# Two-layer transformer block with five attention branches and gated merging

A Trainium2 kernel in raw Bass, and a series of changes to it. Each change is traced through the code, then its result is given.

The kernel runs `DEPTH` = 2 layers, and in each layer PE, ACT and DVE walk the same list `PLAN`, each executing its own share of each step. PE forms projections in the PSUM banks `G`, scores in `S`, transposes in `TP` and attention results in `O`; ACT copies and exponentiates, DVE normalizes, joins and gates, GPSIMD helps with the norms, and SP issues loads. Each engine counts its increments in `Tally` objects, and `at(layer, key)` turns a step's name into the semaphore value to wait for. PE reuses a PSUM bank through `claim`, which waits for the reader recorded in `freed` under the bank's name. `PLACES` and `spread` place the attention, index and norm steps between the matmul groups listed by `ORDER`.

## The inputs

The reference program's inputs, by name, type and shape:

~~~text
x: float32 [1, 512, 1024]
mem: float32 [1, 256, 1024]
ln0_g: float32 [1024]
ln0_b: float32 [1024]
w_in: float32 [2, 1024, 9672]
mla_q_norm: float32 [2, 256]
w_uq: float32 [2, 256, 384]
mla_kv_norm: float32 [2, 128]
w_ukv: float32 [2, 128, 512]
diff_lam: float32 [2, 4, 32]
diff_norm: float32 [2, 64]
w_mem_kv: float32 [2, 1024, 512]
w_branch: float32 [2, 5, 256, 1024]
w_out: float32 [2, 1024, 1024]
ln_g: float32 [2, 1024]
ln_b: float32 [2, 1024]
~~~

## The kernel

This version passes the check below. Parts that the changes do not touch are left out, as marked.

~~~python
from contextlib import ExitStack
import numpy as np
import concourse.bass as bass
from concourse import mybir
F32 = mybir.dt.float32
F32R = mybir.dt.float32r
ALU = mybir.AluOpType
ACT = mybir.ActivationFunctionType
AX = mybir.AxisListType
P = 128
D = 1024
T = 512
DEPTH = 2
NT = T // P
KD = D // P
MEM = 256
NH = 4
HD = 64
BW = NH * HD
N_BRANCH = 5
IH, ID = 8, 32
TOPK = min(256, T // 4)
ROUNDS = TOPK // 8
QL, KVL = 256, 128
MR = 32
ROPE_THETA = 500000.0
ALPHA = (2 * DEPTH) ** 0.25
LN_EPS = 1e-5
RMS_EPS = 1e-6
MASKED = -1.0e30
TAKEN = -3.0e38
NAMES = [("a_q", BW), ("a_k", BW), ("a_v", BW), ("i_q", IH * ID), ("i_k", ID), ("i_w", IH),
         ("b_q", BW), ("b_k", BW), ("b_v", BW), ("c_q", BW), ("c_k", BW), ("c_v", BW),
         ("d_cq", QL), ("d_ckv", KVL), ("d_kr", MR), ("e_q", BW), ("z", N_BRANCH * BW), ("g", N_BRANCH * D)]
OFF = {}
# ... lines 36 to 39 left out
IN_WIDTH = _at
BRANCH = {b: i for i, b in enumerate("ABCDE")}
SCALE = {"A": HD ** -0.5, "B": HD ** -0.5, "C": (HD // 2) ** -0.5, "D": (HD + MR) ** -0.5, "E": HD ** -0.5}
UNITS = NT * NH
CHUNKS = {
# ... lines 45 to 53 left out
        CHUNKS[f"g{_b}{_c}"] = [(OFF["g"] + BRANCH[_b] * D + _c * 512, 512)]
WIDTH = {c: sum(w for _, w in r) for c, r in CHUNKS.items()}
WIDTH["O0"] = WIDTH["O1"] = 512
WIDTH["DU"] = 640
ORDER = ["IX", "E", "A1", "A0", "B1", "B0", "gE0", "gE1", "gB0", "gB1", "C0", "C1", "gA0", "gA1",
         "D0", "D1", "DU", "gC0", "gC1", "gD0", "gD1", "O0", "O1"]
LAG_T, LAG_V = 2, 3
def prep_steps(b, j):
    if b == "D":
        return [("qt", b, j), ("ev", b, j)]
    return ([("qt", b, j // 2)] if j % 2 == 0 else []) + [("ev", b, j)]
def att_steps(b):
    out = [] if b == "E" else [[x] for j in range(2) for x in prep_steps(b, j)]
    for i in range(UNITS + LAG_V):
        out.append([("V", b, i - LAG_V)] if i >= LAG_V else [])
        if 0 <= i - LAG_T < UNITS:
            out[-1].append(("T", b, i - LAG_T))
        out.append([("S", b, i)] if i < UNITS else [])
        if b != "E" and i in (4, 8):
            out[-1] += prep_steps(b, 1 + i // 4)
    return out
def diff_steps():
    out = [[x] for j in range(2) for x in prep_steps("C", j)]
    for i in range(UNITS + 5):
        first, second, third = [], [], []
        if i < UNITS:
            first.append(("S", "C", 2 * i))
            second.append(("S", "C", 2 * i + 1))
        if 0 <= i - 1 < UNITS:
            second.insert(0, ("W", i - 1))
            third.append(("T", "C", i - 1))
        if 0 <= i - 2 < UNITS:
            third.insert(0, ("V", "C", i - 2))
        if i in (4, 8):
            third += prep_steps("C", 1 + i // 4)
        out += [first, second, third]
    return [x for x in out if x]
PLACES = [
    ("top of tile 1", ("A1", 0, 1), ("A0", 1, 1), 0.0),
    ("index scores", ("E", 1, 0), ("A0", 1, 1), 0.0),
    ("index transposes", ("IX", 3, 2), ("E", 1, 1), 0.0),
    ("top of tile 2", ("A0", 2, 2), ("B1", 3, 3), 0.0),
    ("zero halves", ("A0", 3, 0), ("A0", 3, 0), 0.0),
    ("E queries", ("E", 3, 3), ("A1", 0, 1), 0.0),
    ("E attention", ("A1", 0, 2), ("A0", 3, 3), 0.0),
    ("E out", ("B1", 0, 1), ("B1", 1, 1), 0.0),
    ("top of tile 3", ("B0", 2, 1), ("gE1", 2, 3), 0.0),
    ("B attention", ("gE0", 0, 0), ("gE1", 3, 2), 0.0),
    ("B out", ("gE1", 3, 4), ("gB0", 0, 1), 0.0),
    ("norm gains", ("gB0", 1, 0), ("gB0", 1, 0), 0.0),
    ("A attention", ("gB0", 0, 1), ("gB1", 3, 2), 0.0),
    ("A out", ("gB1", 3, 4), ("C0", 0, 3), 0.0),
    ("lambda", ("gB1", 3, 3), ("C0", 0, 2), 0.0),
    ("C attention", ("gA0", 0, 0), ("D0", 2, 3), 0.0),
    ("D norms", ("D0", 3, 1), ("D1", 0, 2), 0.0),
    ("roots and C norms", ("D1", 1, 0), ("D1", 2, 3), 0.0),
    ("D latents", ("D1", 1, 1), ("D1", 3, 1), 0.0),
    ("C out", ("gC0", 0, 0), ("gC0", 0, 2), 0.0),
    ("D attention", ("gC0", 0, 1), ("gC1", 3, 2), 0.0),
    ("D out", ("gC1", 3, 4), ("gD0", 0, 1), 0.0),
]
def units(c):
    return 1 if c == "DU" else 4
WEIGHTS = [(c, u) for c in ORDER for u in range(units(c))]
def parts(c):
    return 5 if c[0] == "g" else 4
def size(c):
    return 10 * P if c[0] == "g" else 2 * WIDTH[c]
def plan():
    groups = []
    for c in ORDER:
# ... lines 125 to 132 left out
    def spread(steps, first, last, bend=0.0):
        a, b = at[first], at[last]
        for i, s in enumerate(steps):
            x = i / len(steps)
            extra[a + int((b - a + 1) * ((1 - bend) * x + bend * x * x) + 1e-6)].extend(s)
# ... lines 138 to 143 left out
    def tiles(*kind):
        return [[kind + (t,)] for t in range(NT)]
# ... lines 146 to 172 left out
PLAN = plan()
def loads():
    out = []
    for c in ORDER:
        if c == "gB1":
            out.append(("prm", 0))
        out += [(c, u) for u in range(units(c))]
    return out
LOADS = loads()
NRAW, NW = 3, 3
UNIT = 10 * P
assert len(LOADS) % NRAW == 0
C_ID, C_MASK = 0, P
C_ROPE = C_MASK + T
R64, R32, RM = 0, 32, 48
ROPE_W = 48 + 2 * MR
C_LAM = C_ROPE + NT * ROPE_W
C_EPS = C_LAM + 2 * DEPTH
C_RE = C_EPS + 2
C_N = C_RE + 1
# ... lines 193 to 214 left out
    def __init__(self, sem, known):
        self.sem, self.n, self.base, self.known = sem, 0, 0, known
    def step(self, key, by=1):
        self.n += by
        self.known.setdefault(key, self.n - self.base if key[0] != "first" else self.n)
        return by
    def layer(self, layer):
        if layer == 1:
            self.known.setdefault("per_layer", self.n - self.base)
        if layer == 0:
            self.known["ahead"] = self.n
        self.base = self.n
    def at(self, layer, key):
        if key[0] == "first":
            return self.known.get(key, 1)
        return self.known.get("ahead", 0) + layer * self.known.get("per_layer", 0) + self.known.get(key, 1)
def build(nc, known, x, mem, ln0_g, ln0_b, w_in, mla_q_norm, w_uq, mla_kv_norm, w_ukv, diff_lam,
          diff_norm, w_mem_kv, w_branch, w_out, ln_g, ln_b, consts, out):
    with ExitStack() as ctx:
        def sb(name, shape, dt=F32):
            return ctx.enter_context(nc.sbuf_tensor(name, shape, dt))
        def tally(name):
            return Tally(ctx.enter_context(nc.semaphore(name)), known.setdefault(name, {}))
        X = sb("residual", [P, NT, D])
        XTH = sb("stationary_head", [P, KD, T], F32R)
        XTL = sb("stationary_rest", [P, KD, T], F32R)
        M = sb("merged", [P, NT, D])
        MK_RAW = M[:].rearrange("p t d -> p (t d)").rearrange("p (s k n) -> p s k n", s=2, k=4)
        MT = M[:].rearrange("p t d -> p (t d)").rearrange("p (b n) -> p b n", b=KD)
        RAW = sb("raw_weights", [P, NRAW, UNIT])
        WH = sb("weights_head", [P, NW, UNIT], F32R)
        WL = sb("weights_rest", [P, NW, UNIT], F32R)
        ST0 = sb("staged_features", [P, NT, 512])
        ST1 = sb("staged_features_2", [P, NT, 512])
        MEMT = ST1[:].rearrange("p t n -> p (t n)").rearrange("p (k n) -> p k n", k=KD)
        VZ = sb("values_and_gates", [P, 2, NT, 512])
        KC = sb("mla_keys", [P, NT, NH, HD + MR])
        TL = sb("score_operands", [P, 9, T], F32R)
        KLZ = sb("key_rests", [P, 2, T], F32R)
        YTH = sb("branch_out_T_head", [P, 2, T], F32R)
        YTL = sb("branch_out_T_rest", [P, 2, T], F32R)
        IX_STAGE = M[:, :, 0:(IH + 1) * 3 * ID].rearrange("p t (h r c) -> p t h r c", h=IH + 1, r=3)
        IX_Q = [None, YTH, YTL, KLZ]
        IX_K = TL[:, 8, :]
        SM = sb("probabilities", [P, 2, T])
        PT = sb("probabilities_T", [P, T])
        TH = sb("activated", [P, 2, 512])
        SC_W = [0, 0, 2 * P, 5 * P]
        SC = sb("index_scores", [P, 9 * P])
        IW = sb("index_weights", [P, NT, IH])
        LN_IN = VZ[:, 0, :, :].rearrange("p t n -> p (t n)")
        MEM_IN = VZ[:, 1, :, :].rearrange("p t n -> p (t n)").rearrange("p (t d) -> p t d", t=2)
        MV = sb("memory_values", [P, 2, BW])
        PRM_N = QL + KVL + HD + 4 * ID
        PRM = sb("layer_norms", [P, PRM_N])
        CN = sb("consts_sb", [P, C_N])
        JNK = KC[:, 0].rearrange("p h c -> p (h c)")[:, 0:QL]
        DS = sb("vector_scratch", [P, 512])
        DF = sb("diff_out", [P, BW])
        MAPS = [SM[:, 0, :], SM[:, 1, :], SC[:, 0:T], SC[:, T:2 * T]]
        CF = sb("map_factors", [P, 4])
        NMX = sb("negated_maxima", [P, 4])
        RS = sb("row_sums", [P, 2, 8])
        RI = sb("reciprocals", [P, 8])
        DEV = sb("deviations", [P, NT])
        MS = sb("mla_norm_sums", [P, NT, 4])
        CS = sb("diff_norm_sums", [P, 2, NH, NT])
        BNS = sb("half_tile_stats", [P, NT, 12])
        BN = sb("norm_stats", [P, 16])
        LAM = sb("lambdas", [P, 8])
        DN = PRM[:, QL + KVL:QL + KVL + HD]
        TOP = sb("top_eight", [P, 8])
        SPILL = nc.dram_tensor("memory_T_kept", (P, KD * MEM), F32, kind="Internal").ap()
        G = [ctx.enter_context(nc.psum_tensor(f"product{i}", [P, 512], F32)) for i in range(NT)]
        U = ctx.enter_context(nc.psum_tensor("branch_product", [P, 512], F32))
        S = ctx.enter_context(nc.psum_tensor("scores", [P, 512], F32))
        TP = ctx.enter_context(nc.psum_tensor("transposed", [P, 512], F32))
        O = ctx.enter_context(nc.psum_tensor("context", [P, 512], F32))
# ... lines 293 to 334 left out
        def new_layer(mine, layer):
            for c in mine:
                c.layer(layer)
        ident = CN[:, C_ID:C_ID + P]
        def mask(w):
            return CN[:, C_MASK + T - w:C_MASK + T]
        def rope(t, off, half):
            at = C_ROPE + t * ROPE_W + off
            return CN[:, at:at + 2 * half], CN[:, at + 2 * half:at + 3 * half], CN[:, at + 3 * half:at + 4 * half]
        def raw_slot(item):
            return LOADS.index(item) % NRAW
        def w_slot(L, item):
            return (L * len(WEIGHTS) + WEIGHTS.index(item)) % NW
# ... lines 348 to 360 left out
        def unit(b, u):
            j, t = divmod(u, NT)
            return t, j, MEM if b == "E" else (t + 1) * P
        def score_unit(b, u):
            return unit(b, u // 2 if b == "C" else u)
        def staged(b):
            return ST0 if b in "AD" else ST1
        def rows(j):
            r = HD * (j % 2)
            return slice(r, r + HD), slice(HD - r, 2 * HD - r)
        def probs(b, u):
            return MAPS[u % 4] if b == "C" else MAPS[u % 2]
        def y_bank(k):
            return ("TP", TP) if k == 0 else ("U", U)
        def l_bank(t):
            return ("TP", TP) if t % 2 == 0 else ("U", U)
        def prep_source(b, j):
            if b == "E":
                return TP, None, 0
            if b == "C":
                return G[2], G[3], HD * (j % 2)
            return G[2], G[3], 0 if b == "D" else HD * (j % 2)
        def vz(b):
            return 0 if b in "AC" else 1
        def before(key_step):
            same = [s for s in PLAN if s[0] == key_step[0]]
            i = same.index(key_step)
            return same[i - 1] if i else None
        block = ctx.enter_context(nc.Block())
        @block.sync
        def _(sp):
            def load_x(t):
                sp.dma_start(X[:, t, :], x[0, t * P:(t + 1) * P, :]).then_inc(x_in[t].sem, x_in[t].step(("first", t), 16))
            def load_mk(L, kh):
                sp.dma_start(MK_RAW[:, kh], w_mem_kv[L, kh * 512:(kh + 1) * 512, :].rearrange(
                    "(k p) n -> p k n", p=P)).then_inc(mk_in[kh].sem, mk_in[kh].step(("mk",), 16))
# ... lines 397 to 409 left out
            for L in range(DEPTH):
# ... lines 411 to 466 left out
                if L + 1 < DEPTH:
                    new_layer(mk_in, L + 1)
                    sp.wait_ge(rest.sem, rest.at(L, ("m", KD - 1)))
                    for kh in range(2):
                        load_mk(L + 1, kh)
# ... lines 472 to 480 left out
            def offset(L, t, key, b):
                pool.wait_ge(gained.sem, gained.at(L, key))
                nc.gpsimd.tensor_tensor(X[:, t, :], X[:, t, :], b, ALU.add).then_inc(normed.sem, normed.step(key))
# ... lines 484 to 503 left out
        def _(pe):
            freed = {}
            def claim(bank):
                if bank in freed:
                    c, L, key = freed.pop(bank)
                    pe.wait_ge(c.sem, c.at(L, key))
            def product3(dst, sh, sl, mh, ml, start, stop):
                nc.tensor.matmul(dst, sh, mh, start=start, stop=False)
                nc.tensor.matmul(dst, sh, ml, start=False, stop=False)
                return nc.tensor.matmul(dst, sl, mh, start=False, stop=stop)
# ... lines 514 to 522 left out
                        freed[f"G{j}"] = (moved, 0, ("first", j))
            for L in range(DEPTH):
                new_layer([gemm, u_done, s_done, t_done, v_done, m_done], L)
                for step in PLAN:
                    kind = step[0]
                    if kind == "grp":
                        _, c, u, t = step
                        w, sw = WIDTH[c], w_slot(L, (c, u))
                        if t == 0:
                            pe.wait_ge(lo_done.sem, lo_done.at(L, (c, u)))
                        if c == "DU":
                            (na, a), (nb, b) = (("S", S), ("O", O)) if t % 2 == 0 else (("U", U), ("TP", TP))
                            claim(nb)
                            claim(na)
                            pe.wait_ge(rest.sem, rest.at(L, ("cj", t)))
                            n = slice(t * P, (t + 1) * P)
                            for k in range(2):
                                cols = slice(k * 384, (k + 1) * 384)
                                product3(a[:, 0:384], TL[:, k, n], TL[:, 3 + k, n], WH[:, sw, cols], WL[:, sw, cols], k == 0, k == 1)
                            product3(b[:], TL[:, 2, n], TL[:, 5, n], WH[:, sw, 768:1280], WL[:, sw, 768:1280],
                                     True, True).then_inc(m_done.sem, m_done.step(("du", t)))
                            freed[na] = (copied, L, ("dq", t))
                            freed[nb] = (copied, L, ("dk", t))
                            continue
                        if c[0] == "g":
# ... lines 548 to 557 left out
                            else:
                                claim("U")
                                if u == 0:
                                    pe.wait_ge(rest.sem, rest.at(L, ("y", c[1], 1)))
                                for k in range(2):
                                    last = product3(U[:], wh[:, 8 + k, :], wl[:, 8 + k, :], YTH[:, k, :], YTL[:, k, :],
# ... lines 564 to 569 left out
                        if c == ORDER[0] and u == 0:
                            pe.wait_ge(rest.sem, rest.at(L, ("x", t, 1)))
                        if c == "O0" and t == 0:
                            pe.wait_ge(rest.sem, rest.at(L, ("m", 2 * u + 1)))
                        wh, wl = (buf[:, sw, 0:2 * w].rearrange("p (k n) -> p k n", k=2) for buf in (WH, WL))
                        n = slice(t * P, (t + 1) * P)
# ... lines 576 to 603 left out
                            for j in range(2):
                                nc.tensor.matmul(banks[j][1][:, 0:MEM], MK_RAW[:, kh, k, j * P:(j + 1) * P], MEMT[:, kk, :],
                                                 start=kk == 0, stop=kk == KD - 1)
                            for j in range(2):
                                last = nc.tensor.matmul(banks[2 + j][1][:, 0:BW], MEMT[:, kk, j * P:(j + 1) * P],
                                                        MK_RAW[:, kh, k, BW:2 * BW], start=kk == 0, stop=kk == KD - 1)
                        last.then_inc(m_done.sem, m_done.step(step))
                        for j, (name, _) in enumerate(banks):
                            freed[name] = (rest, L, ("ek", j)) if j < 2 else (copied, L, ("mkv", j))
                    elif kind == "xj":
                        _, t, j = step
                        name, bank = ("TP", TP) if j == 0 else ("O", O)
                        claim(name)
                        if L == 0 and t == NT - 1:
                            pe.wait_ge(gained.sem, gained.at(0, ("first", "last")))
                        elif L == 0:
                            pe.wait_ge(normed.sem, normed.at(0, ("first", t)))
                        elif t == NT - 1:
                            pe.wait_ge(gained.sem, gained.at(L - 1, ("last",)))
                        else:
                            pe.wait_ge(normed.sem, normed.at(L - 1, ("t", t)))
                        for i in range(4):
                            k = 4 * j + i
                            last = nc.tensor.transpose(bank[:, i * P:(i + 1) * P], X[:, t, k * P:(k + 1) * P], ident)
                        last.then_inc(t_done.sem, t_done.step(step))
                        freed[name] = (rest, L, ("x", t, j))
                    elif kind == "yj":
                        _, b, k = step
                        name, bank = y_bank(k)
                        claim(name)
                        pe.wait_ge(final.sem, final.at(L, (b, 2 * k + 1)))
                        for t in range(NT):
                            last = nc.tensor.transpose(bank[:, t * P:(t + 1) * P],
                                                       VZ[:, vz(b), t, BW + k * P:BW + (k + 1) * P], ident)
                        last.then_inc(t_done.sem, t_done.step(step))
                        freed[name] = (rest, L, ("y", b, k))
                    elif kind == "ixj":
                        t = step[1]
                        pe.wait_ge(roped.sem, roped.at(L, ("IX", t)))
                        for g, (name, bank) in enumerate((("TP", TP), ("S", S))):
                            if t == 0:
# ... lines 645 to 655 left out
                    elif kind == "cj":
                        t = step[1]
                        name, bank = l_bank(t)
                        claim(name)
                        pe.wait_ge(gated.sem, gated.at(L, ("D0", t)))
                        for i in range(3):
                            last = nc.tensor.transpose(bank[:, i * P:(i + 1) * P], ST0[:, t, i * P:(i + 1) * P], ident)
# ... lines 663 to 697 left out
                    elif kind == "S":
# ... lines 699 to 701 left out
                        if t == 0:
                            pe.wait_ge(rest.sem, rest.at(L, ("ev", b, j)))
                            if b == "E" and u == 0:
                                pe.wait_ge(rest.sem, rest.at(L, ("ek", 1)))
                                pe.wait_ge(copied.sem, copied.at(L, ("mkv", 3)))
                        q = slice(t * P, (t + 1) * P)
# ... lines 708 to 727 left out
                            pe.wait_ge(joined.sem, joined.at(L, ("W", u)))
                        else:
                            pe.wait_ge(exped.sem, exped.at(L, (b, u)))
                        src = probs(b, 2 * u if b == "C" else u)
                        for i in range(w // P):
                            last = nc.tensor.transpose(TP[:, i * P:(i + 1) * P], src[:, i * P:(i + 1) * P], ident)
                        last.then_inc(t_done.sem, t_done.step(step))
                        freed["TP"] = (moved, L, step)
                    elif kind == "V":
                        _, b, u = step
                        t, j, w = unit(b, u)
                        if t == 0:
                            claim("O")
                            if b == "D":
                                pe.wait_ge(copied.sem, copied.at(L, ("dk", NT - 1)))
                            elif b != "E":
                                pe.wait_ge(copied.sem, copied.at(L, (b + "1", NT - 1)))
                        pe.wait_ge(moved.sem, moved.at(L, ("T", b, u)))
                        for i in range(w // P):
                            v = MV[:, i, j * HD:(j + 1) * HD] if b == "E" else VZ[:, vz(b), i, j * HD:(j + 1) * HD]
                            last = nc.tensor.matmul(O[:, 0:BW][:, t * HD:(t + 1) * HD], PT[:, i * P:(i + 1) * P], v,
                                                    start=i == 0, stop=i == w // P - 1)
                        last.then_inc(v_done.sem, v_done.step((b, u)))
                        if t == NT - 1:
                            freed["O"] = (summed, L, (b, j))
        @block.scalar
        def _(act):
            th_n = [0]
            th_users = []
            def th_slot(L, key):
                n = th_n[0]
                if n >= 2:
                    Lo, ko = th_users[n - 2]
                    act.wait_ge(used.sem, used.at(Lo, ko))
                th_n[0] += 1
                th_users.append((L, key))
                return n % 2
            def copy(dst, src, scale=1.0):
                return nc.scalar.activation(dst, src, ACT.Copy, scale=scale)
            def chain(ins):
                ins.then_inc(a_chain.sem, a_chain.step(("n",)))
                act.wait_ge(a_chain.sem, a_chain.n)
            def normalize(L, t, key):
                act.wait_ge(summed.sem, summed.at(L, key + ("scale",)))
                nc.scalar.activation(X[:, t, :], X[:, t, :], ACT.Identity, bias=BN[:, 4 * t + 3:4 * t + 4],
                                     scale=BN[:, 4 * t + 2:4 * t + 3]).then_inc(scaled.sem, scaled.step(key))
# ... lines 774 to 784 left out
            for L in range(DEPTH):
                new_layer([head, act_out, copied, exped, moved, rooted, scaled, squared, a_chain], L)
                for step in PLAN:
# ... lines 788 to 797 left out
                    elif step == ("mkv", 1):
# ... lines 799 to 802 left out
                        for j in range(2):
                            copy(MV[:, j, :], (U, S)[j][:, 0:BW]).then_inc(copied.sem, copied.step(("mkv", 2 + j)))
                    elif kind == "mj":
                        b = step[1]
# ... lines 807 to 873 left out
                    elif kind == "lam":
                        act.wait_ge(summed.sem, summed.at(L, ("lam",)))
                        nc.scalar.activation(LAM[:, 2:4], LAM[:, 0:2], ACT.Exp).then_inc(rooted.sem, rooted.step(("lam",)))
                    elif kind == "R":
                        act.wait_ge(squared.sem, squared.at(L, ("D0", NT - 1)))
                        nc.scalar.activation(MS[:, :, 2:4], MS[:, :, 0:2], ACT.Sqrt,
                                             bias=CN[:, C_RE:C_RE + 1]).then_inc(rooted.sem, rooted.step(("D0",)))
                        act.wait_ge(summed.sem, summed.at(L, ("Cn", NH - 1)))
                        nc.scalar.activation(CS[:, 1], CS[:, 0], ACT.Sqrt, scale=1.0 / HD,
                                             bias=CN[:, C_RE:C_RE + 1]).then_inc(rooted.sem, rooted.step(("C",)))
                    elif kind == "grp":
# ... lines 885 to 887 left out
                        if c == "DU":
                            act.wait_ge(m_done.sem, m_done.at(L, ("du", t)))
                            act.wait_ge(inverted.sem, inverted.at(L, ("D0",)))
                            a, b = (S, O) if t % 2 == 0 else (U, TP)
                            copy(ST0[:, t, 0:384], a[:, 0:384], MS[:, t, 2:3]).then_inc(copied.sem, copied.step(("dq", t)))
                            kv = b[:].rearrange("p (h c) -> p h c", h=NH)
                            copy(VZ[:, 1, t, 0:BW].rearrange("p (h c) -> p h c", h=NH), kv[:, :, HD:2 * HD], MS[:, t, 3:4]).then_inc(copied.sem, copied.step(("dv", t)))
                            copy(KC[:, t, :, 0:HD], kv[:, :, 0:HD], MS[:, t, 3:4]).then_inc(copied.sem, copied.step(("dk", t)))
                        elif c in ("A0", "B0", "C0"):
# ... lines 897 to 904 left out
                        elif c in ("E", "A1", "B1", "C1", "D1"):
                            s = th_slot(L, (c, t))
                            act.wait_ge(gemm.sem, gemm.at(L, (c, 3, t)))
                            z0 = 0 if c == "D1" else BW
                            nc.scalar.activation(TH[:, s, 0:BW], G[t][:, z0:z0 + BW], ACT.Tanh, scale=0.5).then_inc(act_out.sem, act_out.step((c, t)))
                            if c != "D1":
                                copy(VZ[:, vz(c[0]), t, 0:BW], G[t][:, 0:BW]).then_inc(copied.sem, copied.step((c, t)))
# ... lines 912 to 930 left out
        def _(dve):
            th_n = [0]
            latest = []
            def note(tally, key):
                latest[:] = [tally, tally.n + 1]
                return tally.step(key)
            def settle():
                if latest:
                    dve.wait_ge(latest[0].sem, latest[1])
            def go(ins):
                ins.then_inc(v_chain.sem, v_chain.step(("n",)))
            def chain(ins):
                ins.then_inc(v_chain.sem, v_chain.step(("n",)))
                dve.wait_ge(v_chain.sem, v_chain.n)
# ... lines 945 to 960 left out
            def half_stats(t, j):
                return nc.vector.bn_stats(BNS[:, t, 6 * j:6 * j + 6], X[:, t, j * 512:(j + 1) * 512])
            def stats(t, key):
                chain(half_stats(t, 1))
                nc.vector.bn_aggr(BN[:, 4 * t:4 * t + 2], BNS[:, t, :]).then_inc(summed.sem, note(summed, key))
            def scale(L, t, root_key, key):
                dve.wait_ge(rooted.sem, rooted.at(L, root_key))
                chain(nc.vector.reciprocal(BN[:, 4 * t + 2:4 * t + 3], DEV[:, t:t + 1]))
                nc.vector.scalar_tensor_tensor(out=BN[:, 4 * t + 3:4 * t + 4], in0=BN[:, 4 * t:4 * t + 1], scalar=-1.0,
                                               in1=BN[:, 4 * t + 2:4 * t + 3], op0=ALU.mult,
                                               op1=ALU.mult).then_inc(summed.sem, note(summed, key + ("scale",)))
            def gain(L, t, key, g):
                dve.wait_ge(scaled.sem, scaled.at(L, key))
                nc.vector.tensor_tensor(X[:, t, :], X[:, t, :], g, ALU.mult).then_inc(gained.sem, note(gained, key))
# ... lines 975 to 988 left out
            for L in range(DEPTH):
                new_layer([masked, joined, topped, inverted, used, gated, roped, final, rest, summed, residual, gained, v_chain], L)
                for step in PLAN:
# ... lines 992 to 1006 left out
                    elif kind == "mj":
                        b = step[1]
                        dve.wait_ge(moved.sem, moved.at(L, step))
                        nc.vector.tensor_tensor(XTL[:, b, :], MT[:, b, :], XTH[:, b, :].bitcast(F32),
                                                ALU.subtract).then_inc(rest.sem, note(rest, ("m", b)))
                    elif kind == "xj":
                        _, t, j = step
# ... lines 1014 to 1016 left out
                        nc.vector.tensor_tensor(XTL[:, 4 * j:4 * j + 4, q], bank[:].rearrange("p (k n) -> p k n", k=4),
                                                XTH[:, 4 * j:4 * j + 4, q].bitcast(F32), ALU.subtract).then_inc(rest.sem, note(rest, ("x", t, j)))
                    elif kind == "yj":
                        _, b, k = step
                        dve.wait_ge(moved.sem, moved.at(L, step))
                        nc.vector.tensor_tensor(YTL[:, k, :], y_bank(k)[1][:], YTH[:, k, :].bitcast(F32),
                                                ALU.subtract).then_inc(rest.sem, note(rest, ("y", b, k)))
                    elif kind == "cj":
                        t = step[1]
                        n = slice(t * P, (t + 1) * P)
                        dve.wait_ge(moved.sem, moved.at(L, step))
                        nc.vector.tensor_tensor(TL[:, 3:6, n], l_bank(t)[1][:, 0:3 * P].rearrange("p (k n) -> p k n", k=3),
                                                TL[:, 0:3, n].bitcast(F32), ALU.subtract).then_inc(rest.sem, note(rest, step))
                    elif step == ("mkv", 1):
                        for j in range(NH):
                            r, o = rows(j)
                            go(nc.vector.memset(TL[o, j, MEM:2 * MEM].bitcast(F32), 0.0))
                        for j in range(NH):
# ... lines 1035 to 1041 left out
                            else:
                                ins.then_inc(rest.sem, note(rest, ("ek", j // 2)))
                    elif kind == "kz":
                        dve.wait_ge(s_done.sem, s_done.at(L, ("I", NT - 1, IH - 1)))
                        for j in range(2):
                            go(nc.vector.memset(KLZ[rows(j)[1], j, :].bitcast(F32), 0.0))
                    elif kind == "ev":
# ... lines 1049 to 1069 left out
                        else:
# ... lines 1071 to 1074 left out
                            if b != "E":
# ... lines 1076 to 1078 left out
                                ins = nc.vector.tensor_tensor(KLZ[r, j % 2, :], ks[r, :], TL[r, slot + 1, :].bitcast(F32), ALU.subtract)
                        ins.then_inc(rest.sem, note(rest, step))
                    elif kind == "I":
                        _, t, h = step
# ... lines 1083 to 1086 left out
                        if h == 0:
                            nc.vector.tensor_scalar(dst, TH[:, s, 0:w], IW[:, t, h:h + 1], 0.0, ALU.mult, ALU.add).then_inc(used.sem, note(used, step))
                        else:
                            dve.wait_ge(used.sem, used.at(L, ("I", t, h - 1)))
                            nc.vector.scalar_tensor_tensor(out=dst, in0=TH[:, s, 0:w], scalar=IW[:, t, h:h + 1], in1=dst,
                                                           op0=ALU.mult, op1=ALU.add).then_inc(used.sem, note(used, step))
                        if h == IH - 1:
                            dve.wait_ge(used.sem, used.at(L, step))
                            chain(nc.vector.tensor_tensor(dst[:, t * P:w], dst[:, t * P:w], mask(P), ALU.add))
                    elif kind in ("top", "take"):
                        _, t, r = step
                        dst = SC[:, SC_W[t]:SC_W[t] + (t + 1) * P]
                        if kind == "take":
                            dve.wait_ge(topped.sem, topped.at(L, ("top", t, r)))
                            ins = nc.vector.match_replace(dst, TOP[:], dst, TAKEN)
                        else:
# ... lines 1103 to 1123 left out
                    elif kind == "V":
# ... lines 1125 to 1133 left out
                        if b != "C":
                            dve.wait_ge(used.sem, used.at(L, (b + "1" if b != "E" else b, NT - 1)))
                            chain(nc.vector.reciprocal(RI[:, 0:4], RS[:, j % 2, 0:4]))
                            nc.vector.tensor_tensor(scratch, o, RI[:, 0:4].unsqueeze(2).to_broadcast([P, NT, HD]),
                                                    ALU.mult).then_inc(summed.sem, note(summed, (b, j)))
                            settle()
                            nc.vector.scalar_tensor_tensor(out=z, in0=scratch, scalar=0.5, in1=z, op0=ALU.mult,
                                                           op1=ALU.mult).then_inc(final.sem, note(final, (b, j)))
                        else:
                            first_sums = RS[:, j % 2, :].rearrange("p (t c) -> p t c", c=2)[:, :, 0]
                            d4 = DF[:].rearrange("p (t c) -> p t c", t=NT)
                            chain(nc.vector.reciprocal(RI[:, 0:4], first_sums))
                            nc.vector.tensor_tensor(d4, o, RI[:, 0:4].unsqueeze(2).to_broadcast([P, NT, HD]),
                                                    ALU.mult).then_inc(summed.sem, note(summed, ("C", j)))
                            dve.wait_ge(summed.sem, summed.at(L, ("C", j)))
                            go(nc.vector.tensor_tensor(scratch, d4, d4, ALU.mult))
                            chain(nc.vector.tensor_tensor(z, z, d4, ALU.mult))
                            nc.vector.tensor_tensor(z, z, DN.unsqueeze(1).to_broadcast([P, NT, HD]),
                                                    ALU.mult).then_inc(gated.sem, note(gated, ("Cz", j)))
                            nc.vector.tensor_reduce(CS[:, 0, j, :], scratch, AX.X, ALU.add).then_inc(summed.sem, note(summed, ("Cn", j)))
                    elif kind == "lam":
# ... lines 1155 to 1161 left out
                        dve.wait_ge(rooted.sem, rooted.at(L, ("lam",)))
                        chain(nc.vector.tensor_tensor(LAM[:, 5:6], LAM[:, 3:4], LAM[:, 2:3], ALU.subtract))
                        chain(nc.vector.tensor_tensor(LAM[:, 4:5], LAM[:, 5:6], CN[:, C_LAM + L:C_LAM + L + 1], ALU.add))
                        chain(nc.vector.tensor_scalar(DN, DN,
                                                      CN[:, C_LAM + DEPTH + L:C_LAM + DEPTH + L + 1], None, ALU.mult))
                    elif kind == "W":
                        i = step[1]
                        t, j, w = unit("C", i)
                        first, second = (probs("C", 2 * i + m)[:, 0:w] for m in range(2))
                        rs = [RS[:, j % 2, 2 * t + m:2 * t + m + 1] for m in range(2)]
                        f = [CF[:, 2 * (i % 2) + m:2 * (i % 2) + m + 1] for m in range(2)]
                        dve.wait_ge(exped.sem, exped.at(L, ("C", 2 * i + 1)))
                        chain(nc.vector.reciprocal(f[0], rs[1]))
                        chain(nc.vector.scalar_tensor_tensor(out=f[1], in0=f[0], scalar=rs[0], in1=LAM[:, 4:5],
                                                             op0=ALU.mult, op1=ALU.mult))
                        nc.vector.scalar_tensor_tensor(out=first, in0=second, scalar=f[1], in1=first, op0=ALU.mult,
                                                       op1=ALU.add).then_inc(joined.sem, note(joined, step))
                    elif kind == "R":
                        dve.wait_ge(rooted.sem, rooted.at(L, ("D0",)))
                        nc.vector.reciprocal(MS[:, :, 2:4], MS[:, :, 2:4]).then_inc(inverted.sem, note(inverted, ("D0",)))
                        dve.wait_ge(rooted.sem, rooted.at(L, ("C",)))
                        nc.vector.reciprocal(CS[:, 1], CS[:, 1]).then_inc(inverted.sem, note(inverted, ("C",)))
                    elif kind == "F":
                        j = step[1]
                        z = VZ[:, 0, :, BW + j * HD:BW + (j + 1) * HD]
                        dve.wait_ge(inverted.sem, inverted.at(L, ("C",)))
                        dve.wait_ge(gated.sem, gated.at(L, ("Cz", j)))
                        nc.vector.tensor_tensor(z, z, CS[:, 1, j, :].unsqueeze(2).to_broadcast([P, NT, HD]),
                                                ALU.mult).then_inc(final.sem, note(final, ("C", j)))
                    elif kind == "grp":
                        _, c, u, t = step
# ... lines 1193 to 1216 left out
                        elif c in ("E", "A1", "B1", "C1", "D1"):
# ... lines 1218 to 1223 left out
                            nc.vector.scalar_tensor_tensor(out=VZ[:, vz(c[0]), t, BW:2 * BW], in0=TH[:, s, 0:BW], scalar=1.0,
                                                           in1=G[t][:, z0:z0 + BW], op0=ALU.add,
                                                           op1=ALU.mult).then_inc(used.sem, note(used, (c, t)))
                        elif c[0] == "g":
                            if t != 4:
# ... lines 1229 to 1234 left out
                            if c[1] == "E":
                                nc.vector.scalar_tensor_tensor(out=m, in0=TH[:, s, :], scalar=1.0, in1=U[:], op0=ALU.add,
                                                               op1=ALU.mult).then_inc(used.sem, note(used, (c, u)))
                            else:
                                chain(nc.vector.scalar_tensor_tensor(out=TH[:, s, :], in0=TH[:, s, :], scalar=1.0, in1=U[:],
# ... lines 1240 to 1254 left out
_INS = ["x", "mem", "ln0_g", "ln0_b", "w_in", "mla_q_norm", "w_uq", "mla_kv_norm", "w_ukv", "diff_lam",
        "diff_norm", "w_mem_kv", "w_branch", "w_out", "ln_g", "ln_b"]
def kernel(**inputs):
# ... lines 1258 to 1264 left out
    for _ in range(2):
        nc = _bacc.Bacc("TRN2", target_bir_lowering=False, num_devices=1)
        args = [nc.dram_tensor(name, a.shape, _mybir.dt.from_np(a.dtype), kind="ExternalInput").ap()
                for name, a in arrays.items()]
        args.append(nc.dram_tensor("out_0_dram", (1, T, D), _mybir.dt.float32, kind="ExternalOutput").ap())
# ... lines 1270 to 1273 left out
~~~

## The check

Each version is built for the chip and then run in the instruction-level simulator with its race detector on. The run must end, and the outputs must be finite and agree with the reference within bounds. A version can fail by a data race (a PSUM bank conflict among them), a semaphore race, a deadlock, NaN or inf, wrong values, a read of memory that it has not written, or a refusal by the build. The simulator fills memory that was never written with NaN and refuses most reads of bytes that still belong to an earlier tile.

## Change 1, to the kernel above

This one passes the check and is taken as given; some later changes start from it.

~~~diff
--- before.py
+++ after.py
@@ -87,24 +87,24 @@
         if i in (4, 8):
             third += prep_steps("C", 1 + i // 4)
         out += [first, second, third]
-    return [x for x in out if x]
+    return out
 PLACES = [
-    ("top of tile 1", ("A1", 0, 1), ("A0", 1, 1), 0.0),
-    ("index scores", ("E", 1, 0), ("A0", 1, 1), 0.0),
-    ("index transposes", ("IX", 3, 2), ("E", 1, 1), 0.0),
-    ("top of tile 2", ("A0", 2, 2), ("B1", 3, 3), 0.0),
     ("zero halves", ("A0", 3, 0), ("A0", 3, 0), 0.0),
-    ("E queries", ("E", 3, 3), ("A1", 0, 1), 0.0),
-    ("E attention", ("A1", 0, 2), ("A0", 3, 3), 0.0),
-    ("E out", ("B1", 0, 1), ("B1", 1, 1), 0.0),
-    ("top of tile 3", ("B0", 2, 1), ("gE1", 2, 3), 0.0),
-    ("B attention", ("gE0", 0, 0), ("gE1", 3, 2), 0.0),
+    ("index transposes", ("E", 0, 0), ("E", 1, 3), 0.0),
+    ("E queries", ("E", 3, 3), ("A1", 1, 2), 0.0),
+    ("E attention", ("A1", 1, 2), ("B1", 1, 0), 0.0),
+    ("index scores", ("E", 2, 0), ("A0", 1, 3), 0.0),
+    ("top of tile 1", ("A1", 0, 3), ("A0", 2, 0), 0.0),
+    ("top of tile 2", ("A0", 2, 1), ("B1", 3, 3), 0.0),
+    ("E out", ("B1", 1, 2), ("B1", 2, 1), 0.0),
+    ("B attention", ("gE0", 0, 4), ("gE1", 3, 3), 0.0),
+    ("top of tile 3", ("gE0", 0, 1), ("gE1", 2, 3), 0.0),
     ("B out", ("gE1", 3, 4), ("gB0", 0, 1), 0.0),
     ("norm gains", ("gB0", 1, 0), ("gB0", 1, 0), 0.0),
-    ("A attention", ("gB0", 0, 1), ("gB1", 3, 2), 0.0),
+    ("A attention", ("gB0", 0, 2), ("gB1", 3, 3), 0.0),
     ("A out", ("gB1", 3, 4), ("C0", 0, 3), 0.0),
     ("lambda", ("gB1", 3, 3), ("C0", 0, 2), 0.0),
-    ("C attention", ("gA0", 0, 0), ("D0", 2, 3), 0.0),
+    ("C attention", ("gA0", 0, 0), ("D0", 3, 1), 0.0),
     ("D norms", ("D0", 3, 1), ("D1", 0, 2), 0.0),
     ("roots and C norms", ("D1", 1, 0), ("D1", 2, 3), 0.0),
     ("D latents", ("D1", 1, 1), ("D1", 3, 1), 0.0),
~~~

## Change 2, on top of change 1

~~~diff
--- before.py
+++ after.py
@@ -109,7 +109,7 @@
     ("roots and C norms", ("D1", 1, 0), ("D1", 2, 3), 0.0),
     ("D latents", ("D1", 1, 1), ("D1", 3, 1), 0.0),
     ("C out", ("gC0", 0, 0), ("gC0", 0, 2), 0.0),
-    ("D attention", ("gC0", 0, 1), ("gC1", 3, 2), 0.0),
+    ("D attention", ("gC0", 0, 2), ("gC1", 3, 3), 0.0),
     ("D out", ("gC1", 3, 4), ("gD0", 0, 1), 0.0),
 ]
 def units(c):
@@ -1171,9 +1171,9 @@
                         rs = [RS[:, j % 2, 2 * t + m:2 * t + m + 1] for m in range(2)]
                         f = [CF[:, 2 * (i % 2) + m:2 * (i % 2) + m + 1] for m in range(2)]
                         dve.wait_ge(exped.sem, exped.at(L, ("C", 2 * i + 1)))
-                        chain(nc.vector.reciprocal(f[0], rs[1]))
-                        chain(nc.vector.scalar_tensor_tensor(out=f[1], in0=f[0], scalar=rs[0], in1=LAM[:, 4:5],
-                                                             op0=ALU.mult, op1=ALU.mult))
+                        chain(nc.vector.reciprocal(f[1], rs[1]))
+                        chain(nc.vector.tensor_tensor(f[0], f[1], rs[0], ALU.mult))
+                        chain(nc.vector.tensor_tensor(f[1], f[0], LAM[:, 4:5], ALU.mult))
                         nc.vector.scalar_tensor_tensor(out=first, in0=second, scalar=f[1], in1=first, op0=ALU.mult,
                                                        op1=ALU.add).then_inc(joined.sem, note(joined, step))
                     elif kind == "R":
~~~

The change shifts the D attention window one place later at each end and computes the factor of step "W" with a reciprocal and two `tensor_tensor` products. Two things are to be checked: whether `f[1]` holds `rs[0] / rs[1]` times `LAM[:, 4:5]` when the last instruction reads it, and whether D's last "V" steps stay ahead of the D "yj" steps in `PLAN`.

In step "W", `chain(nc.vector.reciprocal(f[1], rs[1]))` puts 1 / `rs[1]` in `f[1]`. The second instruction writes `f[0]` as `f[1]` times `rs[0]`, and the third writes `f[1]` as `f[0]` times `LAM[:, 4:5]`. The third does not read `f[1]`, so replacing the reciprocal loses nothing. Each `chain` makes DVE wait for `v_chain.n` before the next instruction, so every operand is complete, and `scalar_tensor_tensor` reads `rs[0]` / `rs[1]` times lambda.

The D window now runs from `("gC0", 0, 2)` to `("gC1", 3, 3)`. `spread` puts list i at `a` plus the whole part of (b - a + 1) times i / `len(steps)`; i is below the length, so nothing lands past `b`. `att_steps("D")` gives 4 preparation lists and 2 * 19 more, 42 in all, and unit 15's "V" is in list 40. `parts` gives a gate chunk five parts, so `("gC1", 3, 4)`, where "D out" opens, lies after that end. PE's "yj" waits on `final` under ("D", 1) and ("D", 3) follow the "V" steps that make them.

Verdict: it passes the check.

Result: the version passed the check.

## Change 3, on top of change 2

~~~diff
--- before.py
+++ after.py
@@ -63,7 +63,7 @@
         return [("qt", b, j), ("ev", b, j)]
     return ([("qt", b, j // 2)] if j % 2 == 0 else []) + [("ev", b, j)]
 def att_steps(b):
-    out = [] if b == "E" else [[x] for j in range(2) for x in prep_steps(b, j)]
+    out = [] if b == "E" else [[x] for j in range(2) for x in prep_steps(b, j)] + [[]]
     for i in range(UNITS + LAG_V):
         out.append([("V", b, i - LAG_V)] if i >= LAG_V else [])
         if 0 <= i - LAG_T < UNITS:
@@ -73,17 +73,18 @@
             out[-1] += prep_steps(b, 1 + i // 4)
     return out
 def diff_steps():
-    out = [[x] for j in range(2) for x in prep_steps("C", j)]
-    for i in range(UNITS + 5):
+    out = [[x] for j in range(2) for x in prep_steps("C", j)] + [[], []]
+    for i in range(UNITS + 3):
         first, second, third = [], [], []
+        if 0 <= i - 3 < UNITS:
+            first.append(("V", "C", i - 3))
+        if 0 <= i - 2 < UNITS:
+            first.append(("T", "C", i - 2))
         if i < UNITS:
             first.append(("S", "C", 2 * i))
             second.append(("S", "C", 2 * i + 1))
         if 0 <= i - 1 < UNITS:
             second.insert(0, ("W", i - 1))
-            third.append(("T", "C", i - 1))
-        if 0 <= i - 2 < UNITS:
-            third.insert(0, ("V", "C", i - 2))
         if i in (4, 8):
             third += prep_steps("C", 1 + i // 4)
         out += [first, second, third]
~~~

The change adds empty slots after the first preparation steps and moves C's "V" and "T" to the front of each round, one round later, with two fewer rounds. Two things are to be checked: whether each "V" reads `PT` before the next unit's "T" refills it, and whether each "T" reads its map in `MAPS` before the exponentials two units later overwrite it.

`PT` is a single buffer. Round i now holds "V" i - 3, "T" i - 2, "S" 2i, "W" i - 1, "S" 2i + 1, so "V" u stands directly ahead of "T" u + 1 in round u + 3. "V" waits for `moved.at(L, ("T", b, u))`, made for round u + 2's "T" u, so `PT` holds unit u. The refill takes unit u + 1 out of `TP`, filled by transposes that PE issues after the matmuls of "V" u. The Trainium skill, TensorE: Matmul & The Clock Gate, states that matmuls start and complete in program order, so the read ends first. `range(UNITS + 3)` ends at i = 18, which yields "V" 15, the last of 16.

"T" u reads `probs(b, 2 * u)`, which is `MAPS[2 * u % 4]`. The next score with that slot is 2u + 4, listed right after "T" u in round u + 2. Whatever fills the map needs that score's matmuls, which complete after the transposes of "T" u. "T" u also waits for `joined` under ("W", u), so DVE has finished with both maps of the unit. The empty lists change only spacing.

Verdict: it passes the check.

Result: the version passed the check.

## Change 4, to the kernel above

~~~diff
--- before.py
+++ after.py
@@ -613,7 +613,8 @@
                     elif kind == "xj":
                         _, t, j = step
                         name, bank = ("TP", TP) if j == 0 else ("O", O)
-                        claim(name)
+                        for part in ("O0", "O1") if j == 1 else (name,):
+                            claim(part)
                         if L == 0 and t == NT - 1:
                             pe.wait_ge(gained.sem, gained.at(0, ("first", "last")))
                         elif L == 0:
@@ -626,7 +627,8 @@
                             k = 4 * j + i
                             last = nc.tensor.transpose(bank[:, i * P:(i + 1) * P], X[:, t, k * P:(k + 1) * P], ident)
                         last.then_inc(t_done.sem, t_done.step(step))
-                        freed[name] = (rest, L, ("x", t, j))
+                        for part in ("O0", "O1") if j == 1 else (name,):
+                            freed[part] = (rest, L, ("x", t, j))
                     elif kind == "yj":
                         _, b, k = step
                         name, bank = y_bank(k)
~~~

The change makes the "xj" step with `j == 1` claim `O0` and `O1` and record its reader under those two names, in place of `O`. Two things are to be checked: whether these transposes into `O` come after the last readers of earlier contents, and whether the next "V" or other writer of `O` comes after the ACT and DVE reads of the "xj" result.

An "xj" step with `j == 1` records (rest, L, ("x", t, 1)) under `O0` and `O1`, and the next such step pops both, so tile t + 1's transposes wait for DVE's subtraction of tile t. In layer 1 the first pop yields only layer 0's ("x", 3, 1), while `O` was last read for D's head 3. PE has by then passed the "yj" wait `final.at(L, (b, 2 * k + 1))` for D with k = 1, that is ("D", 3). DVE makes that increment after the product that reads `o` and after `settle()`, so the read is over.

"V" and "DU" claim "O", which "xj" does not record. Another line orders them: under `if c == ORDER[0] and u == 0:` PE waits for `rest` ("x", t, 1) before each first "IX" group, t = 0 to 3. That subtraction reads `bank` together with `XTH`, the copy taken from the same bank, so both reads have ended. "IX" opens `ORDER`, while E's attention starts at `("A1", 0, 2)` and "DU" comes later. Between "V" and "DU" the records under "O" are untouched.

Verdict: it passes the check.

Result: the version passed the check.

## Change 5, on top of change 1

~~~diff
--- before.py
+++ after.py
@@ -81,9 +81,8 @@
             second.append(("S", "C", 2 * i + 1))
         if 0 <= i - 1 < UNITS:
             second.insert(0, ("W", i - 1))
-            third.append(("T", "C", i - 1))
-        if 0 <= i - 2 < UNITS:
-            third.insert(0, ("V", "C", i - 2))
+        if 0 <= i - 3 < UNITS:
+            third.append(("V", "C", i - 3))
         if i in (4, 8):
             third += prep_steps("C", 1 + i // 4)
         out += [first, second, third]
@@ -109,7 +108,7 @@
     ("roots and C norms", ("D1", 1, 0), ("D1", 2, 3), 0.0),
     ("D latents", ("D1", 1, 1), ("D1", 3, 1), 0.0),
     ("C out", ("gC0", 0, 0), ("gC0", 0, 2), 0.0),
-    ("D attention", ("gC0", 0, 1), ("gC1", 3, 2), 0.0),
+    ("D attention", ("gC0", 0, 2), ("gC1", 3, 3), 0.0),
     ("D out", ("gC1", 3, 4), ("gD0", 0, 1), 0.0),
 ]
 def units(c):
~~~

The change removes C's "T" steps from `diff_steps`, schedules each C "V" one round later, and shifts the D attention window one place later at each end. Two things are to be checked: whether `moved.at(L, ("T", b, u))` names an increment made for each C unit, and whether `PT` holds that unit's transposed probabilities when "V" reads it.

"V" waits with `pe.wait_ge(moved.sem, moved.at(L, ("T", b, u)))`. `Tally.at` adds `known.get(key, 1)`, and a step's key enters `known` only through `step`. With "T" of C out of `PLAN`, no engine steps ("T", "C", u), so each of the 16 waits asks for the layer's first `moved` increment. The earlier step ("xj", 0, 0) has made it by then. The wait names no increment of C's, passes at once, and cannot deadlock.

`PT` is one buffer that a "T" step refills. In `PLACES` "A attention" ends at `("gB1", 3, 3)` and "C attention" starts at `("gA0", 0, 0)`, so the last refill before C is A's unit 15. There j = 3, t = 3 and w = 512, so all 512 columns are written and finite. Every C "V" multiplies A's head 3, tile 3 probabilities by C's values in `VZ`.

"W" still joins C's two maps in `MAPS`, but C's "V" takes only `PT`. The wrong product passes through `d4`, `CS` and `z` into the output. The D window still ends ahead of "D out" at `("gC1", 3, 4)`.

Verdict: it gives wrong values.

Result: the version gave wrong values.

~~~text
output 0 (1, 512, 1024): relative error 6.623e-01 (under 2e-2 is asked for); farthest at (0, 129, 515): 2.918059825897217 for -1.6417522430419922
~~~
